# A change to a kernel

A Trainium2 kernel in raw Bass. Each change is traced through the code before it is run; then its result is given, and at the end why.

## The inputs

From the reference program:

~~~python
D_MODEL = 1024
BATCH = 1
SEQ = 512
DEPTH = 2
GRID_W = 64
CTX_LEN = 256
N_MIXERS = 2
D_FF = 4 * D_MODEL
N_MOD = 6
NORM_EPS = 1e-6
MLA_HEADS = 8
MLA_NOPE = 128
MLA_ROPE = 64
MLA_V = 128
MLA_Q_RANK = 384
MLA_KV_RANK = 256
ROPE_BASE = 10000.0
Q_BLOCK = 128
GLA_HEADS = 4
GLA_DK = D_MODEL // 2 // GLA_HEADS
GLA_DV = D_MODEL // GLA_HEADS
GLA_GATE_RANK = 16
GLA_TAU = 16.0
GLA_CHUNK = 64
N_MIXERS_2 = 4
DN_ALPHA = (2.0 * DEPTH) ** 0.25
DN_BETA = (8.0 * DEPTH) ** -0.25
LN_EPS = 1e-5
GDN_HEADS = 8
GDN_DK = D_MODEL // GDN_HEADS
GDN_DV = D_MODEL // GDN_HEADS
GDN_CONV = 4
GDN_CHUNK = 64
RET_HEADS = 4
RET_DK = D_MODEL // RET_HEADS
RET_DV = 2 * D_MODEL // RET_HEADS
RET_CHUNK = 128
RET_ROPE_BASE = 10000.0
GMLP_CHUNK = 128
GMLP_WIDTH = 2 * D_MODEL
GMLP_GROUPS = 8
SB_HEADS = 16
SB_DH = D_MODEL // SB_HEADS
SB_BLOCK = 128
FFN_HIDDEN = ((8 * D_MODEL // 3 + 255) // 256) * 256
FFN_CONV = 3
F32 = jnp.float32
_drawn_inputs = setup_inputs
def setup_inputs(seed=0):
    out = dict(first_inputs(seed))
    for name, value in second_inputs(seed + 1).items():
        if name != "x":
            out[name + "_2"] = value
    return out
def setup_inputs(seed=0):
    import zlib
    import numpy as np
    out = dict(_drawn_inputs(seed))
    spreads = {}
    factors = {'mla_g_q': 8.0,
     'mla_g_kv': 5.35,
     'gla_b_gate': 3.069,
     'gla_g_o': 51.139,
     'cond_b_2': 34.928,
     'ada_b_2': 4.539,
     'ffn_conv_b_2': 8.0,
     'gdn_norm_w_2': 21.352}
    for name, (base, spread) in spreads.items():
        noise = np.random.default_rng([zlib.crc32(name.encode()), seed]).standard_normal(out[name].shape)
        drawn = base * np.exp(spread * noise) if base else spread * noise
        out[name] = jnp.asarray(drawn.astype(out[name].dtype))
    for name, factor in factors.items():
        out[name] = (out[name] * factor).astype(out[name].dtype)
    return out
~~~

## The kernel

This version passes the check below. Parts that the changes do not touch are left out, as marked.

~~~python
import numpy as np
import concourse.bass as bass
from concourse import mybir
from contextlib import ExitStack
ACT = mybir.ActivationFunctionType
ALU = mybir.AluOpType
F32 = mybir.dt.float32
F32R = mybir.dt.float32r
U32 = mybir.dt.uint32
XY = mybir.AxisListType.XY
P = 128
D = 1024
DB = D // P
CTX, SEQ = 256, 512
T = CTX + SEQ
# ... lines 16 to 20 left out
MLA_H, NOPE, ROPE, Q_RANK, KV_RANK = 8, 128, 64, 384, 256
# ... lines 22 to 64 left out
MOD_SLOTS, MOD_Q = 4, 2
MOD_K = DB // MOD_Q
MOD_CHUNKS = 6 * DB
MOD_IT, MOD_UNIT = MOD_CHUNKS // 4, MOD_CHUNKS // 8
# ... lines 69 to 79 left out
class Steps:
    def __init__(self, eng, sem):
        self.eng, self.sem, self.n, self.it, self.per, self.local = eng, sem, 0, None, 0, 0
    def did(self, ins):
        ins.then_inc(self.sem, 1)
        if self.it is None:
            self.n += 1
        else:
            self.local += 1
    def settle(self):
        v = self.n if self.it is None else self.it * self.per + (self.n + self.local)
        self.eng.wait_ge(self.sem, v)
    def enter(self, it, per):
        self.it, self.per, self.local = it, per, 0
    def leave(self, iterations):
        assert self.local == self.per, (self.local, self.per)
        self.n, self.it = self.n + iterations * self.per, None
def first_and_second_block(nc, A, out):
    ctx = ExitStack()
    with ctx:
        def sb(name, shape, dt=F32):
            return ctx.enter_context(nc.sbuf_tensor(name, shape, dt))
        def sem(name):
            return ctx.enter_context(nc.semaphore(name))
        xT = sb("xT", [P, DB, T])
        base_tab = sb("base_tab", [P, 2 * P])
        ident, ones = base_tab[:, 0:P], base_tab[:, P:2 * P]
        tab = sb("tab", [P, 2048])
        cols = sb("cols", [P, VEC_TILES, P])
# ... lines 109 to 114 stand in the diff
        gate1 = sb("gate1", [P, DB, 2, GATE_RANK])
        gate2 = sb("gate2", [GATE_RANK, 2, P])
        w_ab = sb("w_ab", [P, DB, 16])
        a_dt = sb("a_dt", [GDN_H, 3])
        d_row = sb("d_row", [GDN_H, 2, SEQ])
        d_col = sb("d_col", [P, 5, LT, GDN_H])
        with ExitStack() as plain:
            def first(name, shape):
                return plain.enter_context(nc.sbuf_tensor(name, shape, F32))
            hT = first("hT", [P, DB, T])
            arena = first("arena", [P, FFB * T])
            wring = [first(f"wring{s}", [P, 4096]) for s in range(2)]
        x_lo = sb("x_lo", [P, DB, T], F32R)
        hid_hi, hid_lo = sb("hid_hi", [P, DB, T], F32R), sb("hid_lo", [P, DB, T], F32R)
        x_hi = sb("x_hi", [P, DB, T], F32R)
        sb("others", [P, DB, T])
        w_lo, w_hi = [None, None], [None, None]
        for s in range(2):
            w_lo[s], w_hi[s] = sb(f"w_lo{s}", [P, 2048], F32R), sb(f"w_hi{s}", [P, 2048], F32R)
# ... lines 134 to 151 left out
        y_mlp = carve(DB, T)
        relu = sq
# ... lines 154 to 156 left out
        gpad = carve(2, SEQ + 2)
# ... lines 158 to 231 left out
        mod_w = [a.rearrange("p (k n) -> p k n", k=MOD_K)
                 for a in (tab[:, 0:512], tab[:, 512:1024], tab[:, 1024:1536], rstd[:, 0:512])]
        mod_acc = tab[:, 1536:2048].rearrange("p (s v n) -> p s v n", s=2, v=2)
# ... lines 235 to 243 left out
        tab_in, rtab_in = sem("tab_in"), sem("rtab_in")
        gate2_in = sem("gate2_in")
        out_done = sem("out_done")
        w_loaded = [sem(f"w_loaded{s}") for s in range(2)]
# ... lines 248 to 254 stand in the diff
        dve_step, act_step = sem("dve_step"), sem("act_step")
        vec_turned, cols_ready = sem("vec_turned"), sem("cols_ready")
        x_turned, x_moved = sem("x_turned"), sem("x_moved")
        c_ready, e_ready = sem("c_ready"), sem("e_ready")
        ada_done, mod_ready = sem("ada_done"), sem("mod_ready")
# ... lines 260 to 262 left out
        x_ready = sem("x_ready")
        n_sq, n_used = sem("n_sq"), sem("n_used")
        n_std = sem("n_std")
        n_mul, h_ready = sem("n_mul"), sem("h_ready")
# ... lines 267 to 270 left out
        relu_free = sem("relu_free")
# ... lines 272 to 281 left out
        f_conv, f_silu = sem("f_conv"), sem("f_silu")
# ... lines 283 to 317 left out
        def vec(name, i, n):
            t, r, _ = VEC[name]
            return cols[:, t, r + i:r + i + n]
# ... lines 321 to 325 left out
        def piece(phase, it, i, by=1):
# ... lines 327 to 344 left out
        def _(sp):
            def slot_free(stage, it, j):
                g = GROUP0[stage] + j
                if g >= 2:
                    sp.wait_ge(w_used, g + it * GROUPS[stage])
                return g % 2
            def load(stage, it, j, src, k, n):
                s = slot_free(stage, it, j)
                dst = wring[s][:, 0:k * n].rearrange("p (k n) -> p k n", k=k)
                sp.dma_start(dst, src).then_inc(w_loaded[s], 16)
# ... lines 355 to 359 left out
            def in_columns(stage, w, n, k):
# ... lines 361 to 365 left out
                with sp.Fori(0, its) as it:
                    for j in range(2):
                        load(stage, it, j, wv[:, :, bass.ds(it * (2 * n) + j * n, n)], k, n)
            def mod_pieces(phase, it, i):
                for q in range(MOD_Q):
                    s = mod_slot(i, q)
                    sp.wait_ge(mod_used[s], piece(phase, it, i))
                    sp.dma_start(mod_w[s], aw[phase + 1][:, MOD_K * q:MOD_K * (q + 1), bass.ds(
# ... lines 374 to 386 stand in the diff
            def down(stage, w, k, phase=None):
                wv = blocks(w)
                if phase is not None:
                    sp.wait_ge(n_mul, 40)
                with sp.Fori(0, 4) as it:
                    for j in range(2):
                        load(stage, it, j, wv[:, :, bass.ds(it * (2 * P) + j * P, P)], k, P)
                        for i in range(j * MOD_UNIT, (j + 1) * MOD_UNIT if phase is not None else 0):
                            mod_pieces(phase, it, i)
# ... lines 396 to 399 left out
            with sp.Fori(0, MLA_H // 2) as it:
# ... lines 401 to 410 left out
            with sp.Fori(0, GLA_H) as it:
                sp.wait_ge(acc_ready, UNIT0["gla_head"] - UNITS["gla_head"] + 2 + it * UNITS["gla_head"])
                sp.dma_start(gate2[:, :, :], w2[:, :, bass.ds(it * P, P)]).then_inc(gate2_in, 16)
# ... lines 414 to 418 left out
            sp.wait_ge(g_done, GLA_H + 1)
# ... lines 420 to 432 left out
            def ffn(i):
                up = blocks(A["ffn_up_2"][i])
# ... lines 435 to 437 left out
                if i == 0:
                    sp.wait_ge(d_done, GDN_H // 2 + 1)
# ... lines 440 to 451 left out
            for t in range(LT):
                sp.wait_ge(o_moved, t + 1)
                sp.dma_start(out[0, t * P:(t + 1) * P, :], o_tok[:, t, :]).then_inc(out_done, 16)
            sp.wait_ge(out_done, 16 * LT)
        @block.tensor
        def _(pe):
# ... lines 458 to 468 left out
            def block_ready(k, after):
                if after is not None:
                    pe.wait_ge(h_ready, after + k + 1)
# ... lines 472 to 525 left out
            def mod_sum(phase, it, i, nv):
                pe.wait_ge(mod_used[mod_slot(i, MOD_Q - 1)], piece(phase, it, i) + 1)
# ... lines 528 to 633 left out
            def out_proj(stage, x, n, nk, per):
                for j in range(8):
# ... lines 636 to 638 left out
                    linear(unit(stage, j), w, (j % per) * P, x, n, nk).then_inc(acc_ready, 1)
# ... lines 640 to 653 left out
            def mlp(i, n):
# ... lines 655 to 659 left out
                with pe.Fori(0, 4) as it:
                    for u in range(16):
# ... lines 662 to 664 left out
                        for k in range(DB):
                            if u == 0:
                                input_split(k, DB * i)
                            if u == 8:
                                pe.wait_ge(relu_free, it * DB + (4 * DB * i + k + 3))
# ... lines 670 to 676 left out
            pe.wait_ge(mod_ready, 2)
# ... lines 678 to 894 left out
            def ffn(i):
                up = f"ffn{i}_up"
# ... lines 897 to 976 left out
            pe.wait_ge(x_ready, 64)
            for t in range(LT):
                if t >= 2:
                    pe.wait_ge(o_moved, t - 1)
                for b in range(DB):
                    last = pe.transpose(flat(sc[:, t % 2])[:, b * P:(b + 1) * P],
                                        xT[:, b, CTX + t * P:CTX + (t + 1) * P], ident)
                last.then_inc(o_turned, 1)
        @block.scalar
        def _(act):
            st = Steps(act, act_step)
            f = act.activation
            def squares(name, src, n, ready=None):
                _, b0, nb = NORMS[name]
                for b in range(nb):
                    if ready is not None:
# ... lines 993 to 996 left out
            def deviation(name, n, width, e=0):
                k, b0, nb = NORMS[name]
                act.wait_ge(n_used, b0 + nb)
                i, o = (sc[:, 0, :, 0:HALF], halves(rstd)) if n == T else (sc[:, 0, 0, 0:n], rstd[:, 0:n])
                st.did(f(o, i, ACT.Ln, scale=1.0 / width, bias=eps[:, e:e + 1]))
                st.settle()
                f(o, o, ACT.Exp, scale=-0.5).then_inc(n_std, 1)
            def high_input(n, b, h0):
                act.wait_ge(h_ready, h0 + b + 1)
                f(x_hi[:, b, 0:n], hT[:, b, T - n:T], ACT.Copy).then_inc(x_high, 1)
            def affine(l, q, n, mul0, split=False):
                for b in range(DB):
                    act.wait_ge(n_mul, mul0 + b + 1)
                    if n == T:
                        f(hT[:, b, 0:CTX], hT[:, b, 0:CTX], ACT.Identity, scale=dcol[:, l, q, b, 1:2],
                          bias=mod[:, l, 24 * (q // 2) + b, 1:2])
                    f(hT[:, b, CTX:T], hT[:, b, CTX:T], ACT.Identity, scale=dcol[:, l, q, b, 0:1],
# ... lines 1014 to 1026 stand in the diff
                    f(xT[:, b, CTX:T], xT[:, b, CTX:T], ACT.Identity, scale=col("ln_g_2", (2 * l + i) * DB + b),
                      bias=col("ln_b_2", (2 * l + i) * DB + b)).then_inc(x_ready, 1)
            def x_at(b0, seq=False):
                return lambda b: act.wait_ge(x_ready, b0 + b + 1)
            def y_at(stage):
# ... lines 1032 to 1047 left out
            f(cs[:, :, 0], vec("c", 0, DB), ACT.Silu)
            f(cs[:, :, 1], vec("c_ctx", 0, DB), ACT.Silu).then_inc(c_ready, 1)
            for b in range(DB):
                act.wait_ge(x_turned, b + 1)
                f(xT[:, b, :], flat(sc[:, b % 2])[:, 0:T], ACT.Copy).then_inc(x_moved, 1)
            act.wait_ge(relu_free, 2)
            act.wait_ge(x_moved, DB)
            squares("h0", lambda b: xT[:, b, :], T)
            deviation("h0", T, D)
            act.wait_ge(mod_ready, 1)
# ... lines 1058 to 1063 left out
            scale = (NOPE + ROPE) ** -0.5
            with act.Fori(0, MLA_H // 2) as it:
                for n in range(2 * QT):
                    act.wait_ge(p_max, it * 12 + n + 1)
                    if n % QT < 2:
                        i, o = sc[:, n % 2, 0, 0:CTX], prob[:, n % 2, 0:CTX]
                    else:
                        i, o = sc[:, n % 2, :, 0:HALF], halves(prob[:, n % 2, :])
                    f(o, i, ACT.Exp, bias=small[:, n % 2, 1:2], scale=scale,
                      accum_out=small[:, n % 2, 2:3]).then_inc(p_exp, 1)
            def high_weights(stage, it, j):
                s = loaded(act, stage, it, j)
                f(w_hi[s][:, :], wring[s][:, 0:2048], ACT.Copy).then_inc(w_high, 1)
            def mlp(i, n):
                S = f"mlp{i}"
                def quarter(it, final):
                    for u in range(16):
                        if u % 2 == 0 and u < 14:
                            high_weights(S, it, u // 2 + 1)
                        elif u == 14 and not final:
                            high_weights(S, it + 1, 0)
                        if u < 8:
                            finished(act, S, it, u)
                            act.wait_ge(relu_free, it * 8 + (32 * i + u + 1))
                            r = relu[:, u % 2, 0:n]
                            if n == T:
                                free(f(halves(r), unit(S, u)[:, :, 0:HALF], ACT.Relu), S, u)
                            else:
# ... lines 1092 to 1097 stand in the diff
            emptied(act, "mla_pair", MLA_H // 2 - 1, 33)
            for k in range(DB):
                last = f(cs[:, k, 2:3], cs[:, k, 2:3], ACT.Silu, bias=col("cond_b", k))
            last.then_inc(e_ready, 1)
            y_all = lambda b: hT[:, b, :]
            y_seq = lambda b: hT[:, b, CTX:T]
            x_all = lambda b: xT[:, b, :]
# ... lines 1105 to 1114 stand in the diff
            act.wait_ge(mod_summed, 2 + MOD_CHUNKS)
            deviation("y0m", T, D)
            const(tab[:, 0:1024], A["tab_gla"], tab_in)
            squares("h1", x_all, T, x_at(8))
            deviation("h1", T, D)
            act.wait_ge(mod_ready, 3)
            affine(1, 0, T, 16)
            S = "gla_head"
            with act.Fori(0, GLA_H) as it:
                st.enter(it, 5)
                for d in range(2):
                    emptied(act, S, it, d)
                    st.did(f(g_l, g_z[:, d, :], ACT.Abs))
                    st.settle()
                    st.did(f(g_l, g_l, ACT.Exp, scale=-1.0))
                    st.settle()
                    f(g_l, g_l, ACT.Ln, bias=1.0).then_inc(gl_ready, 1)
                    finished(act, S, it, 2 + d)
                    if d == 0:
                        free(f(g_q, unit(S, 2)[:, 0, :], ACT.Copy, scale=P ** -0.5), S, 2)
                    else:
                        free(f(halves(g_k), unit(S, 3)[:, :, 0:HALF], ACT.Copy), S, 3)
                    act.wait_ge(gG_ready, it * 2 + d + 1)
                    f(g_qt[:, d, :], g_G[:, CTX:T], ACT.Exp, scale=1 / 16)
                    f(g_kt[:, d, :], g_G[:, CTX:T], ACT.Exp, scale=-1 / 16)
                    f(g_ke[:, d, :], g_z[:, d, :], ACT.Exp, scale=1 / 16)
                    f(g_et[:, d, :], g_tot[:, d, :], ACT.Exp, scale=1 / 16).then_inc(gE_ready, 1)
                for d in range(2):
                    finished(act, S, it, 7 + d)
                    free(f(g_kEt[:, d, :], flat(unit(S, 7 + d))[:, 0:5 * P], ACT.Copy), S, 7 + d)
# ... lines 1145 to 1150 left out
                act.wait_ge(gss_ready, it * 1 + 1)
                st.did(f(rstd[:, 0:SEQ], sc[:, 1, 0, :], ACT.Ln, scale=1.0 / GLA_DV, bias=eps[:, 0:1]))
                st.settle()
                f(rstd[:, 0:SEQ], rstd[:, 0:SEQ], ACT.Exp, scale=-0.5).then_inc(gdev_ready, 1)
# ... lines 1155 to 1163 stand in the diff
            act.wait_ge(mod_summed, 2 + 2 * MOD_CHUNKS)
            deviation("y1m", SEQ, D)
            const(tab[:, 0:1664], A["tab_gdn"], tab_in)
            act.wait_ge(mod_ready, 4)
            modulate(2, 0, 24)
# ... lines 1169 to 1173 left out
            st.did(f(sq[0:GDN_H, 0, 0:SEQ], rstd[0:GDN_H, 0:SEQ], ACT.Abs))
            st.settle()
            st.did(f(sq[0:GDN_H, 0, 0:SEQ], sq[0:GDN_H, 0, 0:SEQ], ACT.Exp, scale=-1.0))
            st.settle()
            f(sq[0:GDN_H, 0, 0:SEQ], sq[0:GDN_H, 0, 0:SEQ], ACT.Ln, bias=1.0).then_inc(d_ga, 1)
# ... lines 1179 to 1183 left out
            with act.Fori(0, GDN_H // 2) as it:
                for j in range(3):
                    act.wait_ge(d_conv, it * 3 + max(2, j + 1))
                    if j < 2:
                        act.wait_ge(qk_ready, it * 2 + j + 1)
                        f(d_cp[:, j, :, 3:SEQ + 3], sc[:, j], ACT.Copy).then_inc(qk_moved, 1)
                    else:
                        finished(act, S, it, 0)
                        free(f(d_cp[:, 0, :, 3:SEQ + 3], unit(S, 0), ACT.Copy), S, 0)
# ... lines 1193 to 1196 left out
                for r, (x, y) in enumerate(((d_q, d_Y), (d_k, d_U))):
# ... lines 1198 to 1206 left out
                    free(f(y, unit(S, 4 + 2 * r), ACT.Ln, bias=eps[:, 0:1]), S, 4 + 2 * r)
                    emptied(act, S, it, 4 + 2 * r)
                    f(y, y, ACT.Exp, scale=-0.5).then_inc(d_len, 1)
# ... lines 1210 to 1215 left out
                for l in range(7):
                    finished(act, S, it, 11 + 3 * l)
                    free(f(d_Y, unit(S, 11 + 3 * l), ACT.Copy), S, 11 + 3 * l)
                for c in range(LT):
                    t, j = slice(c * P, (c + 1) * P), 31 + 4 * c
                    finished(act, S, it, j + 1)
                    free(f(d_vn, unit(S, j + 1)[:, :, 0:P], ACT.Copy), S, j + 1)
                    finished(act, S, it, j + 2)
                    free(f(d_o[:, :, t], unit(S, j + 2)[:, :, 0:P], ACT.Copy), S, j + 2)
                emptied(act, S, it, 45)
                f(sq[:, :, 0:SEQ], d_o, ACT.Square).then_inc(d_sq, 1)
                finished(act, S, it, 47)
# ... lines 1228 to 1237 stand in the diff
                    high_weights(up, it, 1)
                    finished(act, up, it, 0)
                    act.wait_ge(f_conv, it * 1 + (HIDB // 2 * i + i + 1))
                    free(f(gpad[:, :, 2:SEQ + 2], unit(up, 0), ACT.Copy), up, 0)
                    act.wait_ge(f_conv, it * 1 + (HIDB // 2 * i + i + 2))
                    f(gsilu, gconv, ACT.Silu).then_inc(f_silu, 1)
                    if not final:
                        high_weights(up, it + 1, 0)
# ... lines 1246 to 1259 stand in the diff
                free(f(r_raw[:, 0], unit(S, 0), ACT.Copy), S, 0)
                finished(act, S, it, 1)
                free(f(r_raw[:, 1], unit(S, 1), ACT.Copy, scale=1 / 16), S, 1)
                act.wait_ge(r_done, it * 1 + 1)
# ... lines 1264 to 1269 left out
                    else:
                        emptied(act, S, it, 10)
                    f(r_sqr[:, b, :], r_o[:, b, :], ACT.Square).then_inc(r_sq, 1)
                finished(act, S, it, 11)
# ... lines 1274 to 1284 stand in the diff
            tt, ts, stt, cp = dve.tensor_tensor, dve.tensor_scalar, dve.scalar_tensor_tensor, dve.tensor_copy
            MUL, ADD, SUB, MIN, MAX = ALU.mult, ALU.add, ALU.subtract, ALU.min, ALU.max
# ... lines 1287 to 1296 stand in the diff
                    st.did(tt(y[:, b], y[:, b], rstd[:, 0:n], MUL))
                st.settle()
                for b in range(DB):
                    if n == T:
                        stt(xT[:, b, 0:CTX], y[:, b, 0:CTX], dcol[:, l, q, b, 1:2], xT[:, b, 0:CTX], MUL, ADD)
                    stt(xT[:, b, CTX:T], y[:, b, n - SEQ:n], dcol[:, l, q, b, 0:1], xT[:, b, CTX:T],
                        MUL, ADD).then_inc(x_ready, 1)
            dve.memset(eps[:, 0:1], 1e-6).then_inc(relu_free, 1)
            dve.memset(eps[:, 1:2], 1e-5 / ALPHA ** 2).then_inc(relu_free, 1)
            dve.wait_ge(vec_turned, 1)
            for t in range(VEC_TILES):
                n = vec_rows[t]
                last = cp(cols[:, t, 0:n], flat(acc[:, 0])[:, t * P:t * P + n])
            last.then_inc(cols_ready, 1)
            dve.wait_ge(cols_ready, 1)
            def modulation(l, i0, i1, nv, src=None):
                if src is None:
                    src = mod_psum[:, MOD_AT:MOD_AT + 48 * nv].rearrange("p (i v) -> p i v", v=nv)
                o = src[:, i0 * DB:i1 * DB]
                for v in range(nv):
                    b = vec("ada_b" if l < 2 else "ada_b_2", 48 * (l % 2) + i0 * DB, (i1 - i0) * DB)
                    st.did(tt(mod[:, l, i0 * DB:i1 * DB, v], o[:, :, v], b, ADD))
                st.settle()
                for q, (m, plus) in enumerate(((1, 1.0), (2, 0.0), (4, 1.0), (5, 0.0))):
                    if not i0 <= m < i1:
                        continue
                    for v in range(nv):
                        src = mod[:, l, m * DB:(m + 1) * DB, v]
                        if l < 2:
                            last = stt(dcol[:, l, q, :, v], src, plus, vec("norm_g", (4 * l + q) * DB, DB), ADD, MUL)
# ... lines 1327 to 1332 stand in the diff
                    s = mod_slot(i, q)
                    dve.wait_ge(mod_loaded[s], piece(phase, it, i, 16))
                    for kk in range(MOD_K):
                        for j, v in enumerate(vs):
                            k = MOD_K * q + kk
                            a, w = mod_acc[:, i % 2, j, :], mod_w[s][:, kk, :]
                            if k == 0:
                                ins = ts(a, w, cs[:, k, v:v + 1], None, MUL)
                            else:
                                ins = stt(a, w, cs[:, k, v:v + 1], a, MUL, ADD)
                        if kk == MOD_K - 1:
                            ins.then_inc(mod_used[s], 1)
                            dve.wait_ge(mod_used[s], piece(phase, it, i) + 1)
                        else:
                            st.did(ins)
                            st.settle()
            normed("h0", T)
# ... lines 1350 to 1353 left out
            for j in range(5):
                finished(dve, "mla_in", 0, j)
                free(cp(halves(cq[:, j, :] if j < 3 else ckv[:, j - 3, :]), unit("mla_in", j)[:, :, 0:HALF]), "mla_in", j)
            finished(dve, "mla_in", 0, 5)
            free(cp(halves(kraw[0:64]), unit("mla_in", 5)[0:64, :, 0:HALF]), "mla_in", 5)
            finished(dve, "mla_rope", 0, 0)
            free(cp(halves(qraw), unit("mla_rope", 0)[:, :, 0:HALF]), "mla_rope", 0)
# ... lines 1361 to 1371 left out
            for name, x, nb, g in (("cq", cq, 3, "mla_g_q"), ("ckv", ckv, 2, "mla_g_kv")):
                deviation_of(name)
                for b in range(nb):
                    stt(x[:, b, :], x[:, b, :], col(g, b), rstd[:, :], MUL, MUL).then_inc(lat_ready, 1)
            S = "mla_pair"
            scale = (NOPE + ROPE) ** -0.5
            with dve.Fori(0, MLA_H // 2) as it:
# ... lines 1379 to 1395 left out
                tt(qr[:, CTX:T], qr[:, CTX:T], ktmp, ADD).then_inc(qrope_ready, 1)
                for n in range(2 * QT + 1):
                    e, t, s = n // QT, n % QT, n % 2
                    if n < 2 * QT:
# ... lines 1400 to 1403 left out
                        ts(small[:, s, 1:2], small[:, s, 0:1], -scale, None, MUL).then_inc(p_max, 1)
# ... lines 1405 to 1409 left out
                    if n < 2 * QT:
# ... lines 1411 to 1413 left out
                        st.settle()
                        ts(prob[:, s, 0:w], prob[:, s, 0:w], small[:, s, 3:4], None, MUL).then_inc(p_ready, 1)
                    if n:
                        m, u = n - 1, 11 + 2 * (n - 1)
                        finished(dve, S, it, u)
                        if m < 8:
                            cp(mod[:, 0, bass.ds(it * 8 + (2 * DB + m), 1), :], unit(S, u)[:, 1:2, 0:2])
                        elif m < 10:
                            cp(cs[:, bass.ds(it * 2 + (m - 8), 1), 2:3], unit(S, u)[:, 1:2, 0:1])
                        free(cp(attn[:, bass.ds(it * 2 + m // QT, 1), (m % QT) * P:(m % QT) * P + P],
# ... lines 1424 to 1426 left out
            modulation(0, 2, 6, 2, mod[:, 0])
            dve.wait_ge(mod_ready, 2)
            for s in range(MOD_SLOTS):
                dve.memset(mod_w[s % 3][:, s // 3, 0:1], 0.0).then_inc(mod_used[s], 1)
            for s in range(2):
                dve.memset(mod_acc[:, s, 0, 0:1], 0.0).then_inc(mod_summed, 1)
            def out_y(stage, n):
                for j in range(8):
                    finished(dve, stage, 0, j)
                    if n == T:
                        ins = cp(halves(hT[:, j, :]), unit(stage, j)[:, :, 0:HALF])
                    else:
                        ins = cp(hT[:, j, CTX:T], unit(stage, j)[:, 0, :])
                    free(ins, stage, j)
            def split_weights(stage, it, j):
                s = (GROUP0[stage] + j) % 2
                dve.wait_ge(w_high, SPLIT0[stage] + j + 1 + it * GROUPS[stage])
                tt(w_lo[s][:, :], wring[s][:, 0:2048], w_hi[s][:, :].bitcast(F32), SUB).then_inc(w_split, 1)
# ... lines 1445 to 1459 stand in the diff
                        if u % 2 == 0 and u < 14:
                            split_weights(S, it, u // 2 + 1)
# ... lines 1462 to 1472 stand in the diff
                                y = halves(y_mlp[:, u - 8, :])
                                ins = tt(y, y, unit(S, u)[:, :, 0:HALF], ADD)
                            else:
                                y = y_mlp[:, u - 8, 0:n]
                                ins = tt(y, y, unit(S, u)[:, 0, 0:n], ADD)
# ... lines 1478 to 1484 stand in the diff
                st.leave(3)
                quarter(3, True)
                dve.wait_ge(mod_summed, 2 + MOD_CHUNKS * (i + 1))
                modulation(i + 1, 0, 6, 2 - i)
# ... lines 1489 to 1495 stand in the diff
            for d in range(2):
                finished(dve, "gla_gate", 0, d)
                free(cp(halves(hgate[0:GATE_RANK, d, :]), unit("gla_gate", d)[0:GATE_RANK, :, 0:HALF]), "gla_gate", d)
            dve.memset(g_AT[:, :, :], 0.0).then_inc(g_done, 1)
# ... lines 1500 to 1503 left out
            with dve.Fori(0, GLA_H) as it:
                st.enter(it, 18)
                dve.wait_ge(g_done, it * 1 + 1)
                for d in range(2):
                    finished(dve, S, it, d)
                    free(ts(halves(g_z[:, d, :]), unit(S, d)[:, :, 0:HALF], dyncol("gla_b_gate", it * 1 + 4 * d), None, ADD), S, d)
                for d in range(2):
                    emptied(dve, S, it, d)
                    dve.wait_ge(gl_ready, it * 2 + d + 1)
                    st.did(stt(g_g, g_z[:, d, :], 0.0, g_l, MIN, SUB))
                    st.settle()
                    if d == 1:
                        dve.wait_ge(gE_ready, it * 2 + 1)
                    st.did(dve.tensor_tensor_scan(g_G, keep64, g_g, 0.0, MUL, ADD))
                    st.settle()
                    st.did(cp(g_tot[:, d, :], c64(g_G)[:, :, 63]))
                    if d == 1:
                        st.did(tt(g_g, g_G, g_g, SUB))
                        st.settle()
                        st.did(tt(c64(g_G), g_tot[:, 1, :].unsqueeze(2).to_broadcast([P, 12, 64]), c64(g_g), SUB))
                    st.settle()
                    tt(c64(g_z[:, d, :]), g_tot[:, d, :].unsqueeze(2).to_broadcast([P, 12, 64]), c64(g_G), SUB).then_inc(gG_ready, 1)
# ... lines 1526 to 1551 left out
                for d in range(2):
                    for i, t in enumerate(order[d]):
# ... lines 1554 to 1556 left out
                        if i == 0:
                            ins = cp(g_S[:, d, 0, :], p)
                        else:
                            ins = stt(g_S[:, d, i, :], g_S[:, d, i - 1, :], g_dec[:, d, t:t + 1], p, MUL, ADD)
# ... lines 1561 to 1565 left out
                        else:
                            st.did(ins)
# ... lines 1568 to 1570 left out
                            st.settle()
                for b in range(2):
                    finished(dve, S, it, 14 + b)
                    free(cp(g_o[:, b, :], unit(S, 14 + b)[:, 0, :]), S, 14 + b)
                dve.wait_ge(gdev_ready, it * 1 + 1)
                for b in range(2):
                    st.did(stt(g_o[:, b, :], g_o[:, b, :], col("gla_g_o", b), rstd[:, 0:SEQ], MUL, MUL))
                st.settle()
                tt(g_out[:, bass.ds(it * 2, 2), :], g_o, g_r, MUL).then_inc(g_done, 1)
# ... lines 1580 to 1586 stand in the diff
            dve.wait_ge(d_ga, 1)
            free(ts(rstd[0:GDN_H, 0:SEQ], unit("gdn_gate", 0)[0:GDN_H, 0, :], a_dt[:, 1:2], None, ADD), "gdn_gate", 0)
            dve.wait_ge(d_ga, 2)
            st.did(stt(rstd[0:GDN_H, 0:SEQ], rstd[0:GDN_H, 0:SEQ], 0.0, sq[0:GDN_H, 0, 0:SEQ], MAX, ADD))
            st.settle()
            st.did(ts(rstd[0:GDN_H, 0:SEQ], rstd[0:GDN_H, 0:SEQ], a_dt[:, 2:3], -1.0, MUL, MUL))
            st.settle()
            dve.wait_ge(tab_in, 48)
            dve.tensor_tensor_scan(d_row[:, 1, :], keep128[0:GDN_H, :], rstd[0:GDN_H, 0:SEQ], 0.0, MUL, ADD).then_inc(d_rows, 1)
# ... lines 1596 to 1598 left out
            cp(d_col[:, 0:2].rearrange("p r c h -> p (r c h)"), sc[:, 1, 0, 0:64]).then_inc(d_gc, 1)
# ... lines 1600 to 1602 left out
            cp(d_col[:, 4], gl)
            tt(d_col[:, 3], gl, d_col[:, 1], SUB).then_inc(d_glr, 1)
            dve.wait_ge(d_ga, 3)
            st.did(ts(d_col[:, 2], d_col[:, 2], -1.0, None, MUL))
            st.settle()
# ... lines 1608 to 1614 left out
            with dve.Fori(0, GDN_H // 2) as it:
# ... lines 1616 to 1661 left out
                cp(chunks(d_U), c8(ident)).then_inc(d_init, 1)
# ... lines 1663 to 1678 left out
                for l in range(7):
# ... lines 1680 to 1685 left out
                    free(tt(d_U, d_U, unit(S, k), SUB), S, k)
# ... lines 1687 to 1695 left out
                for c in range(LT):
                    t, j = slice(c * P, (c + 1) * P), 31 + 4 * c
                    finished(dve, S, it, j)
                    for e in range(2):
                        ins = stt(d_r[:, e, :], unit(S, j)[:, e, 0:P], colh(2, c, it, e), d_V[:, e, t], MUL, ADD)
                        if e:
                            free(ins, S, j)
                        else:
                            st.did(ins)
                    emptied(dve, S, it, j)
                    st.settle()
# ... lines 1707 to 1710 left out
                    for e in range(2):
                        ins = stt(d_S[:, e, :], d_S[:, e, :], colh(4, c, it, e), unit(S, j + 3)[:, e, 0:P], MUL, ADD)
                    free(ins, S, j + 3)
                    emptied(dve, S, it, j + 3)
                dve.wait_ge(d_len, it * 3 + 3)
                st.did(stt(d_o, d_o, col("gdn_norm_w", 0), d_Y, MUL, MUL))
# ... lines 1717 to 1723 stand in the diff
                        free(stt(xT[:, j, CTX:T], unit(stage, j)[:, 0, :], dcol[:, l, q, j, 0:1], xT[:, j, CTX:T], MUL, ADD), stage, j)
                    return
                with dve.Fori(0, 4) as it:
                    st.enter(it, MOD_IT * MOD_Q * (MOD_K - 1) if phase else 0)
                    for j in range(2):
                        if phase:
                            for c in range(j * MOD_UNIT, (j + 1) * MOD_UNIT):
                                mod_chunk(phase, it, c, (2,))
                        finished(dve, stage, it, j)
                        x = xT[:, bass.ds(it * 2 + j, 1), CTX:T]
                        free(stt(x, unit(stage, j)[:, 0:1, :], dcol[:, l, q, bass.ds(it * 2 + j, 1), 0], x, MUL, ADD), stage, j)
                st.leave(4)
                if phase:
# ... lines 1737 to 1754 stand in the diff
                    for tap in (2, 0, 1):
                        for b in range(2):
                            w = dyncol(f"conv_w{i}", it * 2 + (HIDB * tap + b))
                            s = gpad[:, b, tap:tap + SEQ]
                            if tap == 2:
                                ins = ts(gconv[:, b, :], s, w, dyncol("conv_b", it * 2 + (HIDB * i + b)), MUL, ADD)
                            else:
                                ins = stt(gconv[:, b, :], s, w, gconv[:, b, :], MUL, ADD)
                            if tap != 1:
                                st.did(ins)
                        if tap != 1:
                            st.settle()
                    ins.then_inc(f_conv, 1)
                    if not last:
                        split_weights(up, it + 1, 0)
                    dve.wait_ge(f_silu, it * 1 + (HIDB // 2 * i + 1))
                    finished(dve, up, it, 1)
                    free(tt(hid2[:, bass.ds(it * 2, 2), :], gsilu, unit(up, 1), MUL), up, 1)
                with dve.Fori(0, HIDB // 2 - 1) as it:
                    st.enter(it, 2 * 2)
# ... lines 1775 to 1784 stand in the diff
            tcos, tsin = r_tab[:, 0, :], r_tab[:, 1, :]
            S = "ret_head"
            with dve.Fori(0, RET_H) as it:
                st.enter(it, 9)
                for i in range(2):
# ... lines 1790 to 1792 left out
                    st.did(tt(r_tmp[:, 0, :], b, tsin, MUL))
                    st.did(tt(r_tmp[:, 1, :], b, tcos, MUL))
                    st.did(tt(oa, a, tcos, MUL))
                    st.did(tt(ob, a, tsin, MUL))
                    st.settle()
                    tt(oa, oa, r_tmp[:, 0, :], SUB)
                    tt(ob, ob, r_tmp[:, 1, :], ADD).then_inc(r_rotd, 1)
                    dve.wait_ge(r_rotd, it * 2 + i + 1)
                for j in range(2):
                    finished(dve, S, it, 2 + j)
                    free(cp(r_v[:, 2 * j:2 * j + 2, :], unit(S, 2 + j)), S, 2 + j)
# ... lines 1804 to 1811 left out
                for j in range(2):
                    finished(dve, S, it, 8 + j)
                    free(cp(r_o[:, 2 * j:2 * j + 2, :], unit(S, 8 + j)), S, 8 + j)
# ... lines 1815 to 1817 left out
                for b in range(4):
                    ins = stt(r_o[:, b, :], unit(S, 10)[:, 0, :], -1.0 / RET_DV, r_o[:, b, :], MUL, ADD)
                    if b < 3:
                        ins.then_inc(r_cent, 1)
                    else:
                        free(ins, S, 10)
                dve.wait_ge(r_dev, it * 1 + 1)
                st.did(tt(r_o, r_o, rstd[:, 0:SEQ].unsqueeze(1).to_broadcast([P, 4, SEQ]), MUL))
# ... lines 1826 to 1835 stand in the diff
                cp(o_tok[:, t, :], flat(sc[:, t % 2])).then_inc(o_moved, 1)
def tables():
    f = np.float32
    eye = np.eye(P, dtype=f)
# ... lines 1840 to 1876 left out
def kernel(**inputs):
# ... lines 1878 to 1885 left out
    for name, a in given.items():
        arrays[f"in_{name}"] = a
        A[name] = nc.dram_tensor(f"in_{name}", a.shape, _mybir.dt.from_np(a.dtype), kind="ExternalInput").ap()
# ... lines 1889 to 1892 left out
~~~

## The check

Each version is built for the chip and then run in the instruction-level simulator with its race detector on. The run must end, and the outputs must be finite and agree with the reference within bounds. A version can fail by a data race, a semaphore race, a deadlock, NaN or inf, wrong values, a read of memory that it has not written, or a refusal by the build. The simulator fills memory that was never written with NaN and refuses most reads of bytes that still belong to an earlier tile.

## Change 1, to the kernel above

~~~diff
--- before.py
+++ after.py
@@ -109,6 +109,7 @@
         cs = sb("cs", [P, DB, 3])
         mod = sb("mod", [P, 4, 48, 2])
         dcol = sb("dcol", [P, 4, 4, DB, 2])
+        ln_col = sb("ln_col", [P, 3, 2, DB])
         eps = sb("eps", [P, 2])
         sq = sb("sq", [P, 2, T])
         rstd = sb("rstd", [P, T])
@@ -248,7 +249,8 @@
         w_high = sem("w_high")
         w_split = sem("w_split")
         x_high, x_split = sem("x_high"), sem("x_split")
-        hid_square = sem("hid_square")
+        hid_square, hid_high = sem("hid_square"), sem("hid_high")
+        ln_cols = sem("ln_cols")
         w_used = sem("w_used")
         acc_ready = sem("acc_ready")
         acc_free = [sem(f"acc_free{s}") for s in range(2)]
@@ -374,13 +376,14 @@
                         it * (MOD_IT * P) + i * P, P)]).then_inc(mod_loaded[s], 16)
             def mlp(i):
                 w1, w2 = blocks(A["mlp_w1"][i]), blocks(A["mlp_w2"][i])
-                sp.wait_ge(n_mul, 16 + 16 * i)
                 with sp.Fori(0, 4) as it:
                     for g in range(8):
                         if g < 4:
                             load(f"mlp{i}", it, g, w1[:, :, bass.ds(it * D + g * 256, 256)], DB, 256)
                         else:
                             load(f"mlp{i}", it, g, w2[:, bass.ds(it * DB, DB), (g - 4) * 256:(g - 3) * 256], DB, 256)
+                        if g == 1:
+                            sp.wait_ge(n_mul, 16 + 16 * i)
                         for u in range(2 * g - 2, 2 * g if g < 7 else 2 * g + 1):
                             if u in MOD_AFTER:
                                 mod_pieces(i, it, MOD_AFTER[u])
@@ -1014,13 +1017,18 @@
                       bias=mod[:, l, 24 * (q // 2) + b, 0:1]).then_inc(h_ready, 1)
                     if split:
                         high_input(n, b, mul0)
-            def modulate(l, q, x0, split=False):
+            def modulate(l, q, x0):
                 for b in range(DB):
                     act.wait_ge(x_ready, x0 + b + 1)
                     f(hT[:, b, CTX:T], xT[:, b, CTX:T], ACT.Identity, scale=dcol[:, l, q, b, 0:1],
                       bias=mod[:, l, 24 * (q // 2) + b, 0:1]).then_inc(h_ready, 1)
+            def modulate_normed(i, mul0, h0, split):
+                for b in range(DB):
+                    act.wait_ge(n_mul, mul0 + b + 1)
+                    f(hT[:, b, CTX:T], xT[:, b, CTX:T], ACT.Identity, scale=ln_col[:, i, 0, b:b + 1],
+                      bias=ln_col[:, i, 1, b:b + 1]).then_inc(h_ready, 1)
                     if split:
-                        high_input(SEQ, b, x0 + DB)
+                        high_input(SEQ, b, h0)
             def layer_norm_out(l, i, mul0):
                 for b in range(DB):
                     act.wait_ge(n_mul, mul0 + b + 1)
@@ -1092,6 +1100,8 @@
                                 free(f(r, unit(S, u)[:, 0, 0:n], ACT.Relu), S, u)
                             emptied(act, S, it, u)
                             f(r, r, ACT.Square).then_inc(hid_square, 1)
+                            act.wait_ge(hid_square, it * 8 + (32 * i + u + 1))
+                            f(hid_hi[:, u, 0:n], r, ACT.Copy).then_inc(hid_high, 1)
                 with act.Fori(0, 3) as it:
                     quarter(it, False)
                 quarter(3, True)
@@ -1105,10 +1115,10 @@
             x_seq = lambda b: xT[:, b, CTX:T]
             squares("y0", y_all, T, y_at("mla_out"))
             deviation("y0", T, D)
+            high_weights("mlp0", 0, 0)
             squares("h0m", x_all, T, x_at(0))
             deviation("h0m", T, D)
             act.wait_ge(mod_ready, 2)
-            high_weights("mlp0", 0, 0)
             affine(0, 2, T, 8, True)
             mlp(0, T)
             squares("y0m", lambda b: y_mlp[:, b, :], T, lambda b: emptied(act, "mlp0", 3, 8 + b))
@@ -1155,9 +1165,9 @@
             st.leave(GLA_H)
             squares("y1", y_seq, SEQ, y_at("gla_out"))
             deviation("y1", SEQ, D)
+            high_weights("mlp1", 0, 0)
             squares("h1m", x_seq, SEQ, x_at(16))
             deviation("h1m", SEQ, D)
-            high_weights("mlp1", 0, 0)
             affine(1, 2, SEQ, 24, True)
             mlp(1, SEQ)
             squares("y1m", lambda b: y_mlp[:, b, 0:SEQ], SEQ, lambda b: emptied(act, "mlp1", 3, 8 + b))
@@ -1228,10 +1238,9 @@
                 free(f(d_Y, unit(S, 47), ACT.Ln, scale=1.0 / P, bias=eps[:, 0:1]), S, 47)
                 emptied(act, S, it, 47)
                 f(d_Y, d_Y, ACT.Exp, scale=-0.5).then_inc(d_len, 1)
-            def layer_norm(stage, name, l, i, x0, mul0):
+            def layer_norm(name, x0):
                 squares(name, x_seq, SEQ, lambda b: act.wait_ge(n_cent, x0 - 32 + b + 1))
                 deviation(name, SEQ, D, 1)
-                layer_norm_out(l, i, mul0)
             def ffn(i):
                 up = f"ffn{i}_up"
                 def pair(it, final):
@@ -1246,14 +1255,17 @@
                 with act.Fori(0, HIDB // 2 - 1) as it:
                     pair(it, False)
                 pair(HIDB // 2 - 1, True)
-            layer_norm("gdn_out", "ln0", 0, 0, 32, 32)
             high_weights("ffn0_up", 0, 0)
-            modulate(2, 2, 32, True)
+            layer_norm("ln0", 32)
+            act.wait_ge(ln_cols, 1)
+            modulate_normed(0, 32, 40, True)
+            layer_norm_out(0, 0, 32)
             ffn(0)
-            layer_norm("ffn0_down", "ln0f", 0, 1, 40, 40)
+            layer_norm("ln0f", 40)
             const(r_tab[:, :, :], A["tab_ret"].rearrange("p (a n) -> p a n", a=6), rtab_in)
-            act.wait_ge(mod_ready, 5)
-            modulate(3, 0, 40)
+            act.wait_ge(ln_cols, 3)
+            modulate_normed(1, 40, 48, False)
+            layer_norm_out(0, 1, 40)
             S = "ret_head"
             with act.Fori(0, RET_H) as it:
                 finished(act, S, it, 0)
@@ -1274,11 +1286,13 @@
                 free(f(rstd[:, 0:SEQ], unit(S, 11)[:, 0, :], ACT.Ln, scale=1.0 / RET_DV, bias=eps[:, 0:1]), S, 11)
                 emptied(act, S, it, 11)
                 f(rstd[:, 0:SEQ], rstd[:, 0:SEQ], ACT.Exp, scale=-0.5).then_inc(r_dev, 1)
-            layer_norm("ret_out", "ln1", 1, 0, 48, 48)
             high_weights("ffn1_up", 0, 0)
-            modulate(3, 2, 48, True)
+            layer_norm("ln1", 48)
+            modulate_normed(2, 48, 56, True)
+            layer_norm_out(1, 0, 48)
             ffn(1)
-            layer_norm("ffn1_down", "ln1f", 1, 1, 56, 56)
+            layer_norm("ln1f", 56)
+            layer_norm_out(1, 1, 56)
         @block.vector
         def _(dve):
             st = Steps(dve, dve_step)
@@ -1287,10 +1301,17 @@
             def deviation_of(name):
                 k, _, _ = NORMS[name]
                 dve.wait_ge(n_std, k + 1)
-            def normed(name, n):
+            def over_deviation(out, n, x0=None):
+                for b in range(DB):
+                    tt(out[:, b, T - n:T], xT[:, b, T - n:T], rstd[:, 0:n], MUL).then_inc(n_mul, 1)
+                    if x0 is not None and b >= 2:
+                        low_input(n, b - 2, x0)
+                if x0 is not None:
+                    low_input(n, DB - 2, x0)
+                    low_input(n, DB - 1, x0)
+            def normed(name, n, x0=None):
                 deviation_of(name)
-                for b in range(DB):
-                    tt(hT[:, b, T - n:T], xT[:, b, T - n:T], rstd[:, 0:n], MUL).then_inc(n_mul, 1)
+                over_deviation(hT, n, x0)
             def residual(name, n, l, q, y):
                 deviation_of(name)
                 for b in range(DB):
@@ -1327,6 +1348,14 @@
                         else:
                             last = ts(dcol[:, l, q, :, v], src, 1.0, 1.0 if plus else 1.0 / ALPHA, ADD, MUL)
                 last.then_inc(mod_ready, 1)
+                norms = {2: [(0, 2)], 3: [(1, 0), (2, 2)]}.get(l, [])
+                for i, q in norms:
+                    dve.wait_ge(mod_ready, l + 2)
+                    g, b = (vec(name, i * DB, DB) for name in ("ln_g_2", "ln_b_2"))
+                    st.did(tt(ln_col[:, i, 0, :], g, dcol[:, l, q, :, 0], MUL))
+                    st.did(tt(ln_col[:, i, 1, :], b, dcol[:, l, q, :, 0], MUL))
+                    st.settle()
+                    tt(ln_col[:, i, 1, :], ln_col[:, i, 1, :], mod[:, l, 12 * q:12 * q + DB, 0], ADD).then_inc(ln_cols, 1)
             def mod_chunk(phase, it, i, vs):
                 dve.wait_ge(mod_summed, MOD_CHUNKS * phase + i + 1 + it * MOD_IT)
                 for q in range(MOD_Q):
@@ -1445,15 +1474,8 @@
             def low_input(n, b, x0):
                 dve.wait_ge(x_high, x0 + b + 1)
                 tt(x_lo[:, b, T - n:T], hT[:, b, T - n:T], x_hi[:, b, 0:n].bitcast(F32), SUB).then_inc(x_split, 1)
-            def split_input(n, x0):
-                for b in range(DB):
-                    low_input(n, b, x0)
             def mlp(i, n):
                 S = f"mlp{i}"
-                split_weights(S, 0, 0)
-                split_input(n, DB * i)
-                st.did(dve.memset(y_mlp[:, :, 0:n], 0.0))
-                st.settle()
                 dve.wait_ge(e_ready, 1)
                 def quarter(it, last):
                     for u in range(16):
@@ -1462,11 +1484,9 @@
                         elif u == 14 and not last:
                             split_weights(S, it + 1, 0)
                         if u < 8:
-                            dve.wait_ge(hid_square, it * 8 + (32 * i + u + 1))
-                            h, hi, lo = relu[:, u % 2, 0:n], hid_hi[:, u, 0:n], hid_lo[:, u, 0:n]
-                            st.did(cp(hi, h))
-                            st.settle()
-                            tt(lo, h, hi.bitcast(F32), SUB).then_inc(relu_free, 1)
+                            dve.wait_ge(hid_high, it * 8 + (32 * i + u + 1))
+                            tt(hid_lo[:, u, 0:n], relu[:, u % 2, 0:n], hid_hi[:, u, 0:n].bitcast(F32),
+                               SUB).then_inc(relu_free, 1)
                         else:
                             finished(dve, S, it, u)
                             if n == T:
@@ -1478,7 +1498,7 @@
                             free(ins, S, u)
                         if u in MOD_AFTER:
                             mod_chunk(i, it, MOD_AFTER[u], ((0, 1), (2,))[i])
-                per = 8 + MOD_IT * MOD_Q * (MOD_K - 1)
+                per = MOD_IT * MOD_Q * (MOD_K - 1)
                 with dve.Fori(0, 3) as it:
                     st.enter(it, per)
                     quarter(it, False)
@@ -1489,7 +1509,9 @@
                 dve.wait_ge(mod_ready, 3 + i)
             out_y("mla_out", T)
             residual("y0", T, 0, 1, hT)
-            normed("h0m", T)
+            dve.memset(y_mlp[:, :, :], 0.0)
+            split_weights("mlp0", 0, 0)
+            normed("h0m", T, 0)
             mlp(0, T)
             residual("y0m", T, 0, 3, y_mlp)
             normed("h1", T)
@@ -1580,7 +1602,9 @@
             st.leave(GLA_H)
             out_y("gla_out", SEQ)
             residual("y1", SEQ, 1, 1, hT[:, :, CTX:T])
-            normed("h1m", SEQ)
+            dve.memset(y_mlp[:, :, 0:SEQ], 0.0)
+            split_weights("mlp1", 0, 0)
+            normed("h1m", SEQ, DB)
             mlp(1, SEQ)
             residual("y1m", SEQ, 1, 3, y_mlp[:, :, 0:SEQ])
             finished(dve, "gdn_gate", 0, 0)
@@ -1717,7 +1741,8 @@
                 st.settle()
                 tt(d_out[:, bass.ds(it * 2, 2), :], d_o, d_z, MUL).then_inc(d_done, 1)
             st.leave(GDN_H // 2)
-            def add_residual(stage, l, q, loop, phase=None):
+            def add_residual(stage, l, q, loop, x0, phase=None):
+                dve.wait_ge(x_ready, x0)
                 if not loop:
                     for j in range(8):
                         finished(dve, stage, 0, j)
@@ -1737,18 +1762,14 @@
                     dve.wait_ge(mod_summed, 2 + MOD_CHUNKS * (phase + 1))
                     modulation(phase + 1, 0, 6, 1)
                     dve.wait_ge(mod_ready, 3 + phase)
-            def layer_norm(name, i):
+            def layer_norm(name, i, x0=None):
                 dve.wait_ge(n_mean, i + 1)
                 for b in range(DB):
                     stt(xT[:, b, CTX:T], sc[:, 0, 1, :], -1.0 / D, xT[:, b, CTX:T], MUL, ADD).then_inc(n_cent, 1)
                 deviation_of(name)
-                for b in range(DB):
-                    tt(xT[:, b, CTX:T], xT[:, b, CTX:T], rstd[:, 0:SEQ], MUL).then_inc(n_mul, 1)
+                over_deviation(xT, SEQ, x0)
             def ffn(i):
                 up = f"ffn{i}_up"
-                split_weights(up, 0, 0)
-                dve.memset(gpad[:, :, 0:2], 0.0).then_inc(f_conv, 1)
-                split_input(SEQ, DB * (2 + i))
                 def pair(it, last):
                     split_weights(up, it, 1)
                     emptied(dve, up, it, 0)
@@ -1775,10 +1796,12 @@
                     pair(it, False)
                 st.leave(HIDB // 2 - 1)
                 pair(HIDB // 2 - 1, True)
-            add_residual("gdn_out", 2, 1, False)
-            layer_norm("ln0", 0)
+            add_residual("gdn_out", 2, 1, False, 32)
+            split_weights("ffn0_up", 0, 0)
+            dve.memset(gpad[:, :, 0:2], 0.0).then_inc(f_conv, 1)
+            layer_norm("ln0", 0, DB * 2)
             ffn(0)
-            add_residual("ffn0_down", 2, 3, True, 2)
+            add_residual("ffn0_down", 2, 3, True, 40, 2)
             layer_norm("ln0f", 1)
             dve.memset(gpad[:, :, 0:2], 0.0).then_inc(r_done, 1)
             dve.wait_ge(rtab_in, 16)
@@ -1826,10 +1849,12 @@
                 st.settle()
                 tt(r_out[:, bass.ds(it * 4, 4), :], r_o, r_gate, MUL).then_inc(r_done, 1)
             st.leave(RET_H)
-            add_residual("ret_out", 3, 1, False)
-            layer_norm("ln1", 2)
+            add_residual("ret_out", 3, 1, False, 48)
+            split_weights("ffn1_up", 0, 0)
+            dve.memset(gpad[:, :, 0:2], 0.0).then_inc(f_conv, 1)
+            layer_norm("ln1", 2, DB * 3)
             ffn(1)
-            add_residual("ffn1_down", 3, 3, True)
+            add_residual("ffn1_down", 3, 3, True, 56)
             layer_norm("ln1f", 3)
             for t in range(LT):
                 dve.wait_ge(o_turned, t + 1)
~~~

### Trace

1. Hunks in order.
 - `ln_col` [P,3,2,8] fp32 is added.
 - Semaphores `hid_high` and `ln_cols` are added.
 - SP `mlp`: the `n_mul` wait moves behind the loads of g=0 and g=1.
 - ACT: `modulate` loses its split, `modulate_normed` is new, and `mlp` writes `hid_hi`. `high_weights(…,0,0)` moves earlier in four places. `layer_norm` loses its `layer_norm_out`, which is now called after the modulation.
 - DVE: `over_deviation` interleaves `low_input`. `modulation` fills `ln_col`. `split_input` and the `y_mlp` memset leave `mlp`, and `per` loses 8. `add_residual` gains an `x_ready` wait. The `gpad` memset and first `split_weights` move earlier.

2. Space. Bytes per partition: xT 24576, base_tab 1024, tab 8192, cs 96, mod 1536, dcol 1024, eps 8, sq 6144, rstd 3072, gate1 1024, gate2 1024, w_ab 512, a_dt 12, d_row 4096, d_col 640, hT 24576, wring 32768. The arena is taken as 98304, since four [8,768] tensors overlay it. The sum is 208628. `cols` is filled from `flat(acc[:, 0])[:, t * P:…]`; if that is two banks, it is at most 8 tiles, 4096 bytes. With 192 for `ln_col` the total is then at most 212916, about the 208 KiB the Trainium skill's SBUF page leaves after the DMA scratch. FFB and VEC_TILES are not printed. With fewer than 8 tiles in `cols` it fits on these figures.

3. Overlays. `plain` closes before `x_lo` is allocated, so x_lo lies on hT, hid_hi/hid_lo/x_hi/others on the arena, and w_lo/w_hi on the halves of wring. `low_input` is therefore an in-place subtraction at equal indices. Can `over_deviation` break it? For b=2 it multiplies block 2, then subtracts block 0 after `x_high` x0+1. ACT reaches that through `n_mul` mul0+1, the affine, `h_ready`, then the copy to x_hi. Block 0 is final by then and no later block touches it. The last two are drained after the loop, so `x_split` still rises by 8 in order.

4. Does that interleaving deadlock? At b=2 DVE has issued three `n_mul` increments, and ACT needs only one. ACT must have passed `mod_ready` 2, which DVE raised in `modulation(0, 2, 6, …)` before `out_y`. For h1m no later mod wait stands in front. No cycle.

5. First weights. ACT's `high_weights("mlp0", 0, 0)` needs SP's load of group 0. The old SP wait `n_mul` 16 would have blocked it, since h0m comes later on ACT. It now follows g=1, so group 0 needs only `w_used`. At g=1 the wait precedes the `u` loop, range(0,2); for g=0 the range is (-2,0), presumably empty of MOD_AFTER keys. So no mod piece reaches rstd[:,0:512] before `normed` has read it. For mlp1 the value is 32, the same argument. In the ffn, SP's lines 435-451 are mostly left out; the printed `d_done` 5 is met before gdn_out, and `down` still waits `n_mul` 40 for ffn0_down.

6. `y_mlp` memset without settle. Is it complete before `tt(y, y, unit…)`? It is followed by `split_weights` with `w_split`, which the unit matmuls need, and DVE waits for the matmul in `finished(dve, S, it, u)`. The Trainium skill has VectorE as strict FIFO, yet warns that a read-after-write needs a semaphore; the later instruction's increment, returned through PE, supplies one. Older readers of the arena have ended: `out_y` finished all eight units of the output projection.

7. `hid_hi` moves to ACT. ACT squares r, increments `hid_square`, waits it*8+32i+u+1 (it=0,u=0: 1; it=3,u=7: 32; mlp1 start: 33), then copies. DVE waits `hid_high` with the same number and subtracts, then raises `relu_free`. PE waits `relu_free` k+3; with two initial increments that is lo[k] done, hence hi[k]. Could ACT overwrite hid_hi[u] while PE still reads it in units 8-15 of the former quarter? ACT first waits `finished(act, S, it, u)` of the new quarter, and matmuls complete in program order by the Trainium skill's tensor page. The relu buffer is rewritten only after `relu_free` u+1, that is after u-2's subtraction. Closed.

8. Step counts. In a quarter only `mod_chunk` now calls `st.did`: 12 chunks × 2 × 3 = 72, which is the new `per`; the former 8 were the copies. `modulation` runs after `st.leave(3)` or `st.leave(4)`, so its three to six extra counts go into `n`.

9. `ln_col` values. Layer-norm index i uses ln_g_2[i*8…], matching `(2*l+i)*DB` for (0,0), (0,1), (1,0). Products: g·d and b·d+mod, with mod offset 12q: 0 for q=0, 24 for q=2, as `24 * (q // 2)` gave. dcol with plus is src+1. x̂·(g·d)+(b·d+m) equals the old composition. The mod_ready wait is l+2: 4 after l=2, 5 after l=3, both reached by DVE itself. `ln_cols` is 1 after l=2 and 3 after l=3; ACT waits 1 and 3, and the third use follows the 3. All operands are [P,8] in SBUF.

10. Counters in the second block. `n_mul` groups stay 33-40, 41-48, 49-56, 57-64. `h_ready` before ln0 is 40, and the calls pass 40, 48, 56. `x_ready` reaches 32 by DVE, then 40, 48, 56, 64 by ACT, matching `add_residual` arguments 32, 40, 48, 56 and PE's 64.

11. xT hazard. `layer_norm_out` now runs after the modulation, while DVE goes on to `ffn` or the retention heads. Does DVE read xT before g and b are applied? Its next xT access is `add_residual`, which now opens with `dve.wait_ge(x_ready, x0)`. ACT itself reads x̂ before overwriting it, block by block in order. The block's n_mul wait orders it behind DVE's product.

12. `gpad` memset and r_tab. The memset follows `add_residual`, so the output matmul's reads of d_out or r_out are over; x_hi is a separate arena quarter that gpad's surviving use already needs apart. `f_conv` still gets one extra increment per ffn. `const(r_tab…)` now starts after the squares' `n_cent`, behind which DVE touches only xT and rstd until the r_done memset; placement of r_tab is left out.

13. Forecast. No fault was found. The riskiest access is ACT's late in-place write of xT against the next residual, closed by the new `x_ready` wait; second is ACT's `hid_hi` write, closed by `finished`. Remaining risk lies in the omitted SP ffn lines and arena offsets. The run should pass.

Verdict before the run: it passes the check (chance of passing: 84 in 100).

### Result

The version passed the check.

## Why change 1 passed

A near version failed with a data race:

~~~text
RaceCondition: Single-core race (core 0)
WRITE(tab) without proper synchronization with prior op WRITE(tab) which is DVE instruction #2109, but this WRITE is only synchronized with DVE instructions through #2100. The current op is SDMA packets on HWDGE queue of Activation (qActDynamicHW) engines 0,1,2,3,4,5,6,7,8,9,10,11,12,13,14,15 (#28 on engine 0).
Prior Instruction I-10429 : DVE Memset wait:S[dve_step]>=783 out=[dt.float32@tab_set+1536:[[2048, 128], [1, 1]]] mode=Const constant=0  update:S[ln_cols]++1
[cut]
~~~

From that version to this one:

~~~diff
--- before.py
+++ after.py
@@ -1264,5 +1264,5 @@
             layer_norm("ln0f", 40)
             const(r_tab[:, :, :], A["tab_ret"].rearrange("p (a n) -> p a n", a=6), rtab_in)
-            act.wait_ge(ln_cols, 2)
+            act.wait_ge(ln_cols, 3)
             modulate_normed(1, 40, 48, False)
             layer_norm_out(0, 1, 40)
@@ -1356,8 +1356,5 @@
                     st.did(tt(ln_col[:, i, 1, :], b, dcol[:, l, q, :, 0], MUL))
                     st.settle()
-                    st.did(tt(ln_col[:, i, 1, :], ln_col[:, i, 1, :], mod[:, l, 12 * q:12 * q + DB, 0], ADD))
-                    st.settle()
-                if norms:
-                    dve.memset(mod_acc[:, 0, 0, 0:1], 0.0).then_inc(ln_cols, 1)
+                    tt(ln_col[:, i, 1, :], ln_col[:, i, 1, :], mod[:, l, 12 * q:12 * q + DB, 0], ADD).then_inc(ln_cols, 1)
             def mod_chunk(phase, it, i, vs):
                 dve.wait_ge(mod_summed, MOD_CHUNKS * phase + i + 1 + it * MOD_IT)
~~~

The weak place is the carrier of `ln_cols`. `modulation` runs on DVE after the last `mod_chunk`, while ACT, after `act.wait_ge(mod_summed, 2 + 2 * MOD_CHUNKS)` and the y1m deviation, issues `const(tab[:, 0:1664], A["tab_gdn"], tab_in)`. ACT waits `mod_ready` 4 only after that DMA. So anything DVE writes into `tab` inside `modulation(2, …)` is unordered with it.

This version hangs the increment on `tt(ln_col[:, i, 1, :], …)`, which writes only `ln_col`; nothing there touches `tab`. ACT takes 1 and then 3, since l=2 gives one increment and l=3 two.

The near version put the increment on a memset of `mod_acc[:, 0, 0, 0:1]`, which is `tab` column 1536, inside 0:1664. The message names that memset (#2109, `update:S[ln_cols]`) and an ACT-queue DMA write ordered only through #2100. For l=2 the count is one tt, four `dcol` instructions, three `ln_col` instructions, then the memset: nine, as 2109 minus 2100 gives. The DMA is thus likely the `tab_gdn` load; the message does not name it. The rule, two writes need an ordering, comes from the message; a chip was not run.

The trace in hindsight. The forecast was right. Step 11 closed the riskiest moved access, the late write of xT, by `dve.wait_ge(x_ready, x0)`; step 7 did the same for `hid_hi`. Step 8 is false: "its three to six extra counts go into `n`". Only two of the three `ln_col` instructions per norm call `st.did`, so the extra counts are two for l=2 and four for l=3; the verdict does not depend on it. The trace never set the `ln_cols` producer against the `tab_gdn` load, where the near version broke. Step 2 rested on unprinted FFB and VEC_TILES, steps 5 and 12 on left-out SP lines and the place of `r_tab`; the pass settles those doubts for the simulator.

To carry over. When a change adds a semaphore increment to a DVE sequence, check which bytes the carrying instruction writes and whether a DMA on another queue may already be overwriting that buffer before any wait on the sequence's end.
